# A change to a kernel

A Trainium2 kernel in Tile. Each change is traced through the code before it is run; then its result is given, and at the end why.

## The inputs

From the reference program:

~~~python
D_MODEL = 1024
BATCH = 1
SEQ = 256
DEPTH = 2
GRID_W = 64
CTX_LEN = 256
W_CONV = D_MODEL
W_LRU = D_MODEL
W_EVEN = W_CONV + W_LRU
N_LRU_HEADS = 8
LRU_HEAD_DIM = W_LRU // N_LRU_HEADS
CONV_WIDTH = 31
CONV_PAD = (15, 15)
SHORT_CONV_WIDTH = 4
SHORT_CONV_PAD = (2, 1)
LRU_C = 8.0
W_POOL = 2 * D_MODEL
POOL_WINDOWS = (2, 4, 8, 16)
N_POOL_GROUPS = len(POOL_WINDOWS)
POOL_GROUP_DIM = W_POOL // N_POOL_GROUPS
N_EVEN = (DEPTH + 1) // 2
N_ODD = DEPTH // 2
RMS_EPS = 1e-6
LN_EPS = 1e-5
DEPTH_2 = 1
A_HEADS = 4
A_DK = 128
A_DV = 128
A_KW = A_HEADS * A_DK
A_VW = A_HEADS * A_DV
A_CHUNK = 64
B_GROUPS = 4
B_GW = 128
B_W = B_GROUPS * B_GW
B_CHUNK = 2 * GRID_W
D_FF = -(-8 * D_MODEL // (3 * 256)) * 256
N_MOD = 6
EPS = 1e-6
CTX_STATE_COLS = 2 * A_KW + A_VW
IN_COLS = 3 * A_KW + 2 * A_VW + 2 * B_W + 2 * D_MODEL
_drawn_inputs = setup_inputs
def setup_inputs(seed=0):
    out = dict(first_inputs(seed))
    for name, value in second_inputs(seed + 1).items():
        if name != "x":
            out[name + "_2"] = value
    return out
def setup_inputs(seed=0):
    import zlib
    import numpy as np
    out = dict(_drawn_inputs(seed))
    spreads = {}
    factors = {'ev_conv_b': 8.0,
     'ev_ln_g': 5.793,
     'ev_ln_b': 21.59,
     'ev_b_r': 40.606,
     'ev_b_i': 21.451,
     'od_scale': 3.235,
     'ctx_2': 7.93,
     'c_ctx_2': 8.0,
     'b_mod_2': 5.358,
     'g_norm_a_2': 5.222,
     'ln_v_g_2': 8.0,
     'ln_v_b_2': 60.59,
     'b_s_2': 4.482}
    for name, (base, spread) in spreads.items():
        noise = np.random.default_rng([zlib.crc32(name.encode()), seed]).standard_normal(out[name].shape)
        drawn = base * np.exp(spread * noise) if base else spread * noise
        out[name] = __import__('jax').numpy.asarray(drawn.astype(out[name].dtype))
    for name, factor in factors.items():
        out[name] = (out[name] * factor).astype(out[name].dtype)
    return out
~~~

## The kernel

This version passes the check below. Parts that the changes do not touch are left out, as marked.

~~~python
from contextlib import ExitStack
import numpy as np
import concourse.bass as bass
import concourse.tile as tile
from concourse import mybir
F32 = mybir.dt.float32
F32R = mybir.dt.float32r
I32 = mybir.dt.int32
AF = mybir.ActivationFunctionType
ALU = mybir.AluOpType
PSUM = bass.MemoryType.PSUM
LR = 4
LS = 2
NW = 11
MB = (6, 0)
MLATE = 0
TAIL = 400
LSB = 3
FENCE0 = -1
NT2 = 8
EARLY = (1, 1)
NT4 = 11
NUP = 3
CV = [7, 8, 7, 8, 8, 5, 7, 8]
FENCE = -1
DIRECT = ('gv', 'so')
HOLD = ((), (), ())
LATE = [0, 2000, 600, 0]
SW = 512
SW_FROM = 0
START = [('w', 17), ('l', 4), ('x', 0), ('a', 0), ('y', 0), ('k', 0), ('w', 1), ('q', 0), ('w', 4), ('s', 0), ('f', 0), ('z', 0), ('r', 0), ('S', 0), ('a', 1), ('l', 2), ('k', 1), ('Z', 0), ('q', 1), ('f', 1), ('R', 0), ('a', 2), ('l', 2), ('r', 1), ('k', 2), ('q', 2), ('f', 2), ('s', 1), ('z', 1), ('R', 1), ('a', 3), ('l', 2), ('r', 2), ('k', 3), ('S', 1), ('Z', 1), ('q', 3), ('f', 3), ('R', 2), ('a', 4), ('l', 2), ('r', 3), ('k', 4), ('q', 4), ('f', 4), ('s', 2), ('z', 2), ('R', 3), ('a', 5), ('l', 2), ('r', 4), ('k', 5), ('S', 2), ('Z', 2), ('q', 5), ('f', 5), ('R', 4), ('a', 6), ('l', 2), ('r', 5), ('k', 6), ('q', 6), ('f', 6), ('s', 3), ('z', 3), ('R', 5), ('a', 7), ('l', 0), ('r', 6), ('k', 7), ('S', 3), ('Z', 3), ('q', 7), ('f', 7), ('R', 6), ('r', 7), ('R', 7), ('n', 1)]
L0 = [
    ('c', 0), ('glu', 5), ('cv', 3), ('sh', 5), ('d', 0), ('md', 1), ('cv', 5), ('ml', 1), ('glu', 4), ('md', 1),
    ('xb', 0), ('md', 1), ('md', 1), ('glu', 7), ('sh', 4), ('glu', 6), ('gb', 0), ('cv', 4), ('ml', 1), ('xb', 1),
    ('sh', 6), ('ml', 1), ('sh', 7), ('gb', 1), ('cv', 7), ('cv', 6), ('xb', 2), ('rb', 0), ('ml', 1), ('ln', 0),
    ('rb', 1), ('gb', 2), ('lb', 0), ('md', 1), ('xb', 3), ('md', 1), ('rb', 2), ('md', 1), ('gb', 3), ('ga', 1), ('ga', 0),
    ('ml', 1), ('co', 0), ('ml', 1), ('ml', 1), ('rb', 3), ('ml', 1), ('co', 1), ('ga', 2), ('co', 2), ('ra', 0),
    ('ga', 3), ('co', 3), ('ra', 2), ('ra', 1), ('ra', 3),
]
FIRST = [(), (('sh', 0),), (('sh', 1), ('cv', 0)), (('sh', 2), ('cv', 1), ('sh', 3), ('cv', 2))]
L1 = [
    ('u', 0, 0), ('u', 0, 1), ('ml', 1, 0), ('md', 1, 0), ('u', 1, 0), ('gate', 0, 0), ('gate', 1, 0), ('md', 1, 0),
    ('gate', 0, 1), ('grp', 0, 0), ('gate', 1, 1), ('row', 0, 0), ('u', 2, 0), ('u', 1, 1), ('gate', 2, 0),
    ('ml', 1, 0), ('u', 2, 1), ('grp', 1, 0), ('gate', 2, 1), ('row', 1, 1), ('row', 1, 0), ('grp', 2, 0),
    ('row', 0, 1), ('c2', 0, 0), ('u', 3, 0), ('u', 3, 1), ('gate', 3, 0), ('row', 2, 1), ('row', 2, 0),
    ('gate', 3, 1), ('grp', 3, 0), ('row', 3, 0), ('row', 3, 1),
]
L2 = [
    ('vc', 1), ('vc', 0), ('f', 0), ('vt', 1), ('q', 1), ('md', 1), ('md', 1), ('f', 1), ('f', 2), ('md', 1), ('vt', 0),
    ('md', 1), ('md', 1), ('q', 0), ('f', 3), ('so', 0), ('ctx', 0), ('chunk', 0), ('gu', 0),
    ('intra', 0), ('intra', 1), ('gv', 0), ('ctx', 1), ('gv', 1), ('md', 1), ('inter', 0), ('inter', 1),
    ('chunk', 1), ('gu', 1), ('inter', 2), ('fn', 'gu'), ('inter', 4), ('so', 1), ('intra', 3), ('fn', 'gv'),
    ('ga', 0), ('md', 1), ('intra', 2), ('ml', 1), ('sgu', 0), ('inter', 3), ('ga', 1), ('ml', 1), ('ml', 1),
    ('inter', 5), ('inter', 6), ('gb', 0), ('gb', 2), ('ga', 2), ('inter', 7), ('ga', 3), ('ml', 1), ('oa', 0),
    ('gb', 3), ('fn', 'so'), ('gb', 1),
]
L2B = [('p', 0), ('p', 1), ('row', 0), ('p', 2), ('md', 1), ('p', 3), ('row', 1), ('row', 2), ('ml', 1), ('row', 3)]
L3 = [
    ('up', 0), ('up', 1), ('up', 2), ('up', 3), ('up', 4), ('down', 0), ('down', 1), ('up', 5), ('md', 1), ('up', 6),
    ('down', 2), ('up', 7), ('md', 1), ('up', 12), ('md', 1), ('up', 8), ('up', 9), ('up', 10), ('down', 3),
    ('md', 1), ('down', 4), ('up', 11), ('md', 1), ('down', 5), ('up', 20), ('up', 14), ('up', 13), ('up', 15),
    ('up', 16), ('up', 17), ('up', 18), ('down', 8), ('down', 6), ('down', 7), ('up', 19), ('up', 21), ('down', 9),
    ('down', 10),
]
ON_DVE = ('gate1', 'gate2', 'shift3', 'scale3', 'gate3')
LOADS = [('r', 0, 0), ('m', 1, 0), ('r', 0, 1), ('m', 2, 0), ('m', 3, 0), ('r', 1, 0), ('r', 1, 1), ('m', 4, 0), ('r', 2, 0), ('m', 5, 0), ('r', 2, 1), ('m', 6, 0), ('r', 3, 0), ('m', 7, 0), ('r', 3, 1), ('c', 0, 0)]
P = 128
D = 1024
KT = 8
T = 256
NF = 22
H = 4
TD = 12
GS = (0, 1)
VEC = [
    ("c", 8), ("c_ctx", 8), ("c_2", 8), ("c_ctx_2", 8), ("norm_g", 16), ("mod_b", 48),
    ("ev_conv_w", 256), ("taps", 8 * TD), ("ev_conv_b", 8), ("ev_ln_g", 8), ("ev_ln_b", 8), ("ev_sconv_w", 32),
    ("ev_sconv_b", 8), ("ev_b_r", 16), ("ev_b_i", 16), ("ev_lam", 16), ("od_scale", 16),
    ("final_g", 8), ("b_mod_2", 48), ("g_mix_2", 8), ("g_ffn_2", 8), ("lb_gamma_2", 16),
    ("g_norm_a_2", 1), ("g_final_2", 8),
]
VOFF = {}
_o = 0
for _n, _c in VEC:
    VOFF[_n] = (_o, _c)
    _o += _c
NV = _o
C_ID, C_SEL, C_SEL2, C_SEL4, C_MOD, C_CNT, C_MF, C_MB, C_RF = 0, 128, 136, 138, 142, 174, 430, 558, 686
NC = 942
def constants():
    a = np.zeros((P, NC), np.float32)
    a[:, C_ID:C_ID + P] = np.eye(P)
    for j in range(4):
        for i in range(2):
            a[32 * j + i, C_SEL + 2 * j + i] = 1.0
            a[32 * j + i, C_SEL2 + i] = 1.0
            a[32 * j + i, C_SEL4 + 2 * (j % 2) + i] = 1.0
    a[:, C_MOD:C_MOD + 32] = np.arange(P)[:, None] // 4 == np.arange(32)
    t = np.arange(64)
    for g, w in enumerate((2, 4, 8, 16)):
        cnt = np.minimum(t + w // 2, 64) - np.maximum(t - w // 2, 0)
        a[:, C_CNT + 64 * g:C_CNT + 64 * (g + 1)] = 1.0 / cnt
    s = np.arange(P)[:, None]
    u = np.arange(P)[None, :]
    same = (s // 64) == (u // 64)
    a[:, C_MF:C_MF + P] = same & (s <= u)
    a[:, C_MB:C_MB + P] = same & (s >= u)
    q = np.arange(T) % 64
    a[:, C_RF:C_RF + T] = q != 0
    return a
def pack(inp):
    def cols(w, lo, hi):
        return w[:, lo:hi]
    def piece_k8(*parts):
        ws = [p.reshape(KT, P, -1) for p in parts]
        return np.concatenate(ws, axis=2).transpose(1, 0, 2).reshape(P, 2048)
    def piece_rows(w):
        return w.reshape(2, P, D).transpose(1, 0, 2).reshape(P, 2048)
    wp = []
    ev = inp["ev_w_in"][0]
    for r, g in ((0, 0), (0, 1), (1, 0), (1, 1)):
        w = ev[512 * r:512 * (r + 1)]
        w = np.concatenate([w[:, 256 * g:256 * (g + 1)], w[:, D + 256 * g:D + 256 * (g + 1)]], axis=1)
        wp.append(w.reshape(4, P, 512).transpose(1, 0, 2).reshape(P, 2048))
    wr, wi = inp["ev_w_r"][0], inp["ev_w_i"][0]
    gates = np.stack([wr[0], wi[0], wr[1], wi[1]], axis=1).transpose(2, 0, 1, 3).reshape(P, 4, 1024).transpose(1, 0, 2)
    wo = inp["ev_w_out"][0]
    part = {
        "glu": lambda m: piece_k8(ev[:, 128 * m:128 * (m + 1)], ev[:, D + 128 * m:D + 128 * (m + 1)]),
        "xb": lambda m: piece_k8(ev[:, 3 * D + 256 * m:3 * D + 256 * (m + 1)]),
        "gb": lambda m: piece_k8(ev[:, 4 * D + 256 * m:4 * D + 256 * (m + 1)]),
        "ga": lambda m: piece_k8(ev[:, 2 * D + 256 * m:2 * D + 256 * (m + 1)]),
        "ra": lambda m: piece_rows(wo[256 * m:256 * (m + 1)]),
        "rb": lambda m: piece_rows(wo[D + 256 * m:D + 256 * (m + 1)]),
    }
    for name, m in L0:
        if name in part:
            wp.append(part[name](m))
    od = inp["od_w_in"][0]
    oo = inp["od_w_out"][0]
    part = {
        "u": lambda g, j: piece_k8(od[:, 512 * g + 256 * j:512 * g + 256 * (j + 1)]),
        "gate": lambda g, j: piece_k8(od[:, 2048 + 512 * g + 256 * j:2048 + 512 * g + 256 * (j + 1)]),
        "grp": lambda g, j: inp["od_w_grp"][0][g].reshape(4, P, 512).transpose(1, 0, 2).reshape(P, 2048),
        "row": lambda g, j: piece_rows(oo[512 * g + 256 * j:512 * g + 256 * (j + 1)]),
    }
    for name, g, j in L1:
        if name in part:
            wp.append(part[name](g, j))
    w2 = inp["w_in_2"][0]
    col = {"vt": 1024, "q": 1536, "f": 0, "so": 2048, "gu": 2560, "gv": 3072, "ga": 3584, "gb": 4608}
    seen = set()
    for name, m in L2:
        name = "vt" if name == "vc" else name
        if name in col and (name, m) not in seen:
            seen.add((name, m))
            c = col[name] + 256 * m
            wp.append(piece_k8(w2[:, c:c + 256]))
    pa, pb, w_o = inp["w_pa_2"][0], inp["w_pb_2"][0], inp["w_o_2"][0]
    for name, m in L2B:
        if name == "p":
            ws = [w[:, 256 * m:256 * (m + 1)].reshape(4, P, 256) for w in (pa, pb)]
            wp.append(np.concatenate(ws, axis=0).transpose(1, 0, 2).reshape(P, 2048))
        elif name == "row":
            wp.append(piece_rows(w_o[256 * m:256 * (m + 1)]))
    up, dn = inp["w_up_2"][0], inp["w_down_2"][0]
    F = NF * P
    for name, m in L3:
        if name == "up":
            wp.append(piece_k8(up[:, 128 * m:128 * (m + 1)], up[:, F + 128 * m:F + 128 * (m + 1)]))
        elif name == "down":
            wp.append(piece_rows(dn[256 * m:256 * (m + 1)]))
    wp = np.stack(wp)
    mw, mw2 = inp["mod_w"], inp["w_mod_2"][0]
    m0, m1 = mw[0], mw[1]
    first = np.stack([np.concatenate([m0[:, P * k:P * (k + 1)], m0[:, D + P * k:D + P * (k + 1)]], axis=1)
                      for k in range(8)]).reshape(8, KT, P, 256).transpose(0, 2, 1, 3)
    full = lambda *w: np.concatenate(w, axis=1).reshape(8, P, 2048)
    half = lambda w: w.reshape(4, 2, P, D).transpose(0, 2, 1, 3).reshape(4, P, 2048)
    blk = lambda w, i: w[:, D * i:D * (i + 1)]
    mp = np.concatenate([first.reshape(8, P, 2048), full(blk(m0, 2), blk(m1, 0)), half(blk(m1, 1)),
                         half(blk(mw2, 0)), half(blk(mw2, 1)), half(blk(m1, 2).T), *(half(blk(mw2, i).T) for i in range(2, 6))])
    taps = np.concatenate([inp["ev_conv_w"][0], np.zeros((1, D), np.float32)]).reshape(8, 4, 8, 4, 32)
    taps = taps.transpose(4, 1, 2, 0, 3).reshape(P, 256)
    given = {**inp, "ev_conv_w": taps.T, "taps": inp["ev_conv_w"][0][:TD]}
    vec = np.concatenate([np.asarray(given[n]).reshape(-1, P) for n, _ in VEC], axis=0).T
    act = [np.asarray(inp[n][0]).T.reshape(KT, P, T).transpose(1, 0, 2) for n in ("x", "ctx", "ctx_2")]
    rep = lambda a: np.broadcast_to(np.asarray(a).reshape(1, 512), (P, 512))
    tok = np.concatenate([inp["w_s_2"][0].transpose(2, 0, 1).reshape(P, 512), rep(inp["b_s_2"]),
                          rep(inp["ln_v_g_2"]), rep(inp["ln_v_b_2"])], axis=1)
    arr = {"gates": gates, "wp": wp, "mp": mp, "vec": vec, "xT": act[0], "cT": act[1], "c2T": act[2], "tok": tok,
           "cst": constants(), "crow": np.stack([np.asarray(inp[n]).reshape(D) for n in ("c", "c_2")])}
    return {k: np.ascontiguousarray(v) for k, v in arr.items()}
def build(tc, gates, wp, mp, vec, xT, cT, c2T, tok, cst, crow, out, dbg=None):
    nc = tc.nc
    dbg = dbg or {}
    ctx = ExitStack()
    pool = lambda name, bufs=1, **kw: ctx.enter_context(tc.tile_pool(name=name, bufs=bufs, **kw))
    def tap(name, ap):
        if name in dbg:
            nc.sync.dma_start(dbg[name], ap)
    con = pool("con")
    w_p = pool("w", NW)
    wk = pool("wk")
    psum = pool("ps", space=PSUM)
    def t4(name, shape=(P, 4, T), dt=F32):
        return wk.tile(list(shape), dt, name=name, tag="t4", bufs=NT4)
    def t2(name, shape=(P, 512), dt=F32):
        return wk.tile(list(shape), dt, name=name, tag="t2", bufs=NT2)
    def t1(name, shape=(P, T), dt=F32):
        return wk.tile(list(shape), dt, name=name, tag="t1", bufs=5)
    def pair(name, dt=F32):
        return [t4(f"{name}{i}", dt=dt) for i in range(2)]
    HH = con.tile([P, 2, 2, KT, T + 2], F32R, name="hh")
    def h_parts(seq, full=False):
        return [HH[:, i, seq, :, :] if full else HH[:, i, seq, :, 0:T] for i in range(2)]
    def bank(tag, bufs):
        return psum.tile([P, 512], F32, tag=tag, bufs=bufs, name=tag)
    mm_bank = lambda: bank("mm", 2)
    ms_bank = lambda: bank("ms", 2)
    acc_bank = lambda: bank("acc", 4)
    V = con.tile([P, NV], F32, name="V")
    nc.sync.dma_start(V, vec)
    X = con.tile([P, KT, T], F32, name="X")
    nc.sync.dma_start(X, xT)
    C = con.tile([P, C_CNT], F32, name="C")
    def v(name, i=0, n=1):
        o, _ = VOFF[name]
        return V[:, o + i:o + i + n]
    ident = C[:, C_ID:C_ID + P]
    sel = C[:, C_SEL:C_SEL + 8]
    sel2 = C[:, C_SEL2:C_SEL2 + 2]
    sel4 = C[:, C_SEL4:C_SEL4 + 4]
    ones = con.tile([P, P], F32, name="ones")
    nc.vector.memset(ones, 1.0)
    eps6 = con.tile([P, 1], F32, name="eps6")
    nc.vector.memset(eps6, 1e-6)
    eps12 = con.tile([P, 1], F32, name="eps12")
    nc.vector.memset(eps12, 1e-12)
    mhalf = con.tile([P, 2], F32, name="mhalf")
    nc.vector.memset(mhalf, -0.5)
    tables, fence = {}, []
    def order_after(i, before):
        tc.add_manual_dep(i, before.name, mybir.DependencyInfo(mybir.DependencyClass.NoSync, mybir.DependencyReason.DATA),
                          reason="engine order")
    def act(out, in_, func, **kw):
        i = nc.scalar.activation(out, in_, func, **kw).ins
        if "last" in tables:
            order_after(i, tables["last"])
        tables["last"] = i
        return i
    def table(name):
        i = nc.scalar.preload_act_table_set(name).ins
        if "last" in tables:
            order_after(i, tables["last"])
        tables["last"] = i
    def flat(ap):
        return ap.rearrange("p a t -> p (a t)")
    def split(hi, lo, src):
        a = nc.scalar.copy(hi, src).ins
        return a, nc.vector.tensor_tensor(out=lo, in0=src, in1=hi.bitcast(F32), op=ALU.subtract).ins
    npieces = wp.shape[0]
    raws, pieces, taken = [], [], [0]
    def halves(raw, width):
        hi, lo = (w_p.tile([P, 2048], F32R, name="w") for i in range(2))
        for c in range(0, 2048, width):
            c = slice(c, c + width)
            ops = split(hi[:, c], lo[:, c], raw[:, c])
            tables["split"] = ops[0]
            if fence:
                for a, b in zip(ops, fence[-1]):
                    order_after(a, b)
        return hi, lo
    def load_ahead(n_raw, n_split):
        while len(raws) < min(npieces, taken[0] + n_raw):
            r = w_p.tile([P, 2048], F32, name="w")
            nc.sync.dma_start(r, wp[len(raws)])
            raws.append(r)
        while len(pieces) < min(npieces, taken[0] + n_split):
            i = len(pieces)
            pieces.append(halves(raws[i], SW if i > SW_FROM else 2048))
            raws[i] = None
    def start_piece():
        r = w_p.tile([P, 2048], F32, name="w")
        raws.append(None)
        pieces.append(None)
        taken[0] += 1
        return r, wp[taken[0] - 1]
    def piece(last=False):
        load_ahead(LR, LSB if last else LS)
        taken[0] += 1
        p = pieces[taken[0] - 1]
        pieces[taken[0] - 1] = None
        return p
    def cut(pc, **kw):
        (k, n), = kw.items()
        return [w.rearrange(f"p ({k} m) -> p {k} m", **kw) for w in pc]
    def mm3(o, wh, wl, xh, xl, start, stop):
        nc.tensor.matmul(o, wh, xh, start=start, stop=False)
        nc.tensor.matmul(o, wh, xl, start=False, stop=False)
        nc.tensor.matmul(o, wl, xh, start=False, stop=stop)
    def mm_w(o, w, x, at, start, stop):
        if len(w) == 1:
            nc.tensor.matmul(o, w[0][at], x[0], start=start, stop=stop)
        else:
            mm3(o, w[0][at], w[1][at], x[0], x[1], start, stop)
    def mm_cols(o, w, j, h):
        for k in range(KT):
            mm_w(o, w, [x(k) if callable(x) else x[:, k, :] for x in h], np.s_[:, k, 128 * j:128 * (j + 1)], k == 0, k == KT - 1)
    def cols_both(o, w, j):
        for k in range(KT):
            mm_w(o, w, [HH[:, i, :, k, 0:T] for i in range(2)], np.s_[:, k, 128 * j:128 * (j + 1)], k == 0, k == KT - 1)
    def cols_split(pc, name):
        w = cut(pc, k=KT)
        o = []
        for j in range(2):
            b = mm_bank()
            c = np.s_[128 * j:128 * (j + 1)]
            for k in range(KT):
                nc.tensor.matmul(b, w[0][:, k, c], HH[:, :, 0, k, 0:T], start=k == 0, stop=False)
                nc.tensor.matmul(b[:, 0:T], w[1][:, k, c], HH[:, 0, 0, k, 0:T], start=False, stop=k == KT - 1)
            o.append(t1(name))
            nc.scalar.copy(o[j], b[:, T:512])
            nc.vector.tensor_tensor(out=o[j], in0=o[j], in1=b[:, 0:T], op=ALU.add)
        return o
    def cols2(pc, h):
        b = mm_bank()
        w = cut(pc, k=KT)
        for j in range(2):
            mm_cols(b[:, T * j:T * (j + 1)], w, j, h)
        return b
    def toks(o, w, h, s):
        for k in range(KT):
            a, b = h[0][:, k, 128 * s:128 * (s + 1)], h[1][:, k, 128 * s:128 * (s + 1)]
            nc.tensor.matmul(o, a, w[0][:, k, :], start=k == 0, stop=False)
            nc.tensor.matmul(o, a, w[1][:, k, :], start=False, stop=False)
            nc.tensor.matmul(o, b, w[0][:, k, :], start=False, stop=k == KT - 1)
    def mm_rows(banks, pc, x, first, last):
        w = cut(pc, k=2)
        for m in range(8):
            o = banks[m // 2][:, T * (m % 2):T * (m % 2 + 1)]
            for k in range(2):
                mm_w(o, w, x(k), np.s_[:, k, 128 * m:128 * (m + 1)],
                     first and k == 0 and m % 2 == 0, last and k == 1 and m % 2 == 1)
    def acc_of(acc, m):
        return acc[m // 2][:, T * (m % 2):T * (m % 2 + 1)]
    def small(name, n=2):
        return con.tile([P, n], F32, name=name, tag="small", bufs=4)
    def spread(col):
        dg = t1("dg", (P, 2, P))
        nc.vector.tensor_scalar(out=dg[:, 0, :], in0=ident, scalar1=col[:, 0:1], scalar2=None, op0=ALU.mult)
        nc.scalar.activation(dg[:, 1, :], ident, AF.Copy, scale=col[:, 1:2])
        b = ms_bank()
        for i in range(2):
            nc.tensor.matmul(b[:, 128 * i:128 * (i + 1)], ones, dg[:, i, :], start=i == 0, stop=i == 1)
        return b[:, 0:T]
    def rstd_of(ms, n, eps):
        c = small("rs")
        nc.vector.tensor_scalar(out=c, in0=ms, scalar1=1.0 / n, scalar2=eps, op0=ALU.mult, op1=ALU.add)
        nc.gpsimd.tensor_tensor(c, c, mhalf, ALU.pow)
        return spread(c)
    S = con.tile([P, KT, 32], F32, name="S")
    S2 = con.tile([P, KT, 32], F32, name="S2")
    nc.gpsimd.memset(S, 0.0)
    nc.gpsimd.memset(S2, 0.0)
    for s, a, b in ((S, "c", "c_ctx"), (S2, "c_2", "c_ctx_2")):
        act(s[:, :, 0], v(a, 0, 8), AF.Silu)
        act(s[:, :, 1], v(b, 0, 8), AF.Silu)
    warm_bank = [None]
    def warm(n):
        for i in range(n):
            nc.tensor.matmul(warm_bank[0][:, 0:P], ones, ones, start=True, stop=True)
    start_pm = {}
    def mod_load(k, load):
        w = w_p.tile([P, KT, 256], F32, name="w")
        load(w, mp[k].rearrange("p (k m) -> p k m", k=KT))
        start_pm[k] = w
    def mod_part(k):
        w, b = start_pm[k], ms_bank()
        for i in range(2):
            for j in range(4):
                nc.tensor.matmul(b[32 * j:32 * (j + 1), 0:256], S[:, 4 * i + j, :], w[:, 4 * i + j, :], start=i == 0, stop=i == 1)
        start_pm[k] = b
    def mod_row(k):
        b = start_pm[k]
        start_pm[k] = b, t1("row")
        nc.scalar.copy(start_pm[k][1], b[:, 0:256])
    def mod_start(k):
        b, row = start_pm.pop(k)
        pv = b[:, 256:260]
        for i in range(2):
            nc.tensor.matmul(pv[:, 2 * i:2 * (i + 1)], row[:, 128 * i:128 * (i + 1)], sel2, start=True, stop=True)
        two = lambda a: a.to_broadcast([P, 2])
        nc.vector.scalar_tensor_tensor(out=A0[:, k, :], in0=pv[:, 2:4], scalar=v("norm_g", k), in1=two(b1[:, k:k + 1]),
                                       op0=ALU.mult, op1=ALU.add)
        start_pm[k] = pv
    def mod_shift(k):
        nc.vector.tensor_scalar(out=S0[:, k, :], in0=start_pm.pop(k)[:, 0:2], scalar1=v("mod_b", k), scalar2=None, op0=ALU.add)
    md = {}
    def x_vector(block, c, w):
        name, s, bias = block
        if c == 0:
            md[name] = con.tile([P, 8, 1], F32, name=name)
        o = md[name]
        for i in range(2):
            nc.vector.scalar_tensor_tensor(out=w[:, i, :], in0=w[:, i, :], scalar=1.0, in1=s, op0=ALU.mult, op1=ALU.mult,
                                           accum_out=o[:, 2 * c + i, :])
        if c == 3:
            nc.vector.tensor_tensor(out=o[:, :, 0], in0=o[:, :, 0], in1=bias, op=ALU.add)
    crows = [con.tile([P, D], F32, name=f"crow{i}") for i in range(2)]
    def cond_rows():
        for i, r in enumerate(crows):
            c = crow[i:i + 1, :]
            nc.sync.dma_start(r, bass.AP(c.tensor, c.offset, [[0, P], [1, D]]))
            act(r, r, AF.Silu)
    def mod_groups():
        at = 8
        late = yield
        for blocks in ((("gate0", S, v("mod_b", 16, 8)), ("shift1", S, v("mod_b", 24, 8))), (("scale1", S, v("mod_b", 32, 8)),),
                       (("shift2", S2, v("b_mod_2", 0, 8)),), (("scale2", S2, v("b_mod_2", 8, 8)),),
                       (("gate1", crows[0], v("mod_b", 40, 8)),), (("gate2", crows[1], v("b_mod_2", 16, 8)),),
                       (("shift3", crows[1], v("b_mod_2", 24, 8)),), (("scale3", crows[1], v("b_mod_2", 32, 8)),),
                       (("gate3", crows[1], v("b_mod_2", 40, 8)),)):
            nb = len(blocks)
            chunks = 4 * nb
            pm = None
            for c in range(chunks):
                w = w_p.tile([P, 2048], F32, name="w")
                nc.sync.dma_start(w, mp[at])
                at += 1
                here = tc.cur_priority
                tc.cur_priority += late
                if blocks[0][0] in ON_DVE:
                    x_vector(blocks[0], c, w.rearrange("p (k m) -> p k m", k=2))
                    tc.cur_priority = here
                    late = yield
                    continue
                if c == 0:
                    pm = ms_bank()
                for j in range(4):
                    k, s = (c, blocks[j // 2][1]) if nb == 2 else (2 * c + j // 2, blocks[0][1])
                    nc.tensor.matmul(pm[32 * j:32 * (j + 1), :], s[:, k, :], w[:, 512 * j:512 * (j + 1)],
                                     start=c == 0, stop=c == chunks - 1)
                if c == chunks - 1:
                    row = t2("row")
                    nc.scalar.copy(row, pm)
                    pt = ms_bank()
                    n = 4 * nb
                    for b in range(4):
                        nc.tensor.matmul(pt[:, n * b:n * (b + 1)], row[:, 128 * b:128 * (b + 1)], sel if nb == 2 else sel4,
                                         start=True, stop=True)
                    pv = pt[:, 0:4 * n].rearrange("p (b h j i) -> p h b j i", b=4, h=nb, i=2)
                    tc.cur_priority = here + TAIL
                    for h, (name, _, bias) in enumerate(blocks):
                        o = con.tile([P, 8, 2], F32, name=name)
                        for i in range(2):
                            nc.vector.tensor_tensor(out=o[:, :, i].rearrange("p (j b) -> p b j", b=4), in0=pv[:, h, :, :, i],
                                                    in1=bias.rearrange("p (j b) -> p b j", b=4), op=ALU.add)
                        md[name] = o
                tc.cur_priority = here
                late = yield
    mods = mod_groups()
    next(mods)
    def mod_chunks(n, late=0):
        for _ in range(n):
            try:
                mods.send(late)
            except StopIteration:
                return
    def mod_vector(name):
        while name not in md:
            mod_chunks(1)
        return md[name]
    def scale_g(name, g, sc, i):
        a = con.tile([P, 8], F32, name=name)
        nc.vector.scalar_tensor_tensor(out=a, in0=sc[:, :, i], scalar=1.0, in1=g, op0=ALU.add, op1=ALU.mult)
        return a
    def shift_of(name, sc, i):
        a = con.tile([P, 8], F32, name=name)
        nc.vector.tensor_copy(a, sc[:, :, i])
        return a
    def modulate_k(k, xk, rs, a, sh, h):
        t = t1("xa")
        nc.vector.scalar_tensor_tensor(out=t, in0=xk, scalar=a, in1=rs, op0=ALU.mult, op1=ALU.mult)
        a = nc.scalar.activation(h[0][:, k, :], t, AF.Identity, bias=sh).ins
        b = nc.vector.scalar_tensor_tensor(out=h[1][:, k, :], in0=t, scalar=sh, in1=h[0][:, k, :].bitcast(F32),
                                           op0=ALU.add, op1=ALU.subtract).ins
        return a, b
    def modulate(x_ap, rs, a, sh, h):
        for k in range(KT):
            ops = modulate_k(k, x_ap(k), rs, a[:, k:k + 1], sh[:, k:k + 1], h)
            if k == FENCE:
                fence.append(ops)
    def token_sums(sums):
        ms = ms_bank()
        for i in range(2):
            nc.tensor.matmul(ms[:, i:i + 1], sums[:, 128 * i:128 * (i + 1)], ones[:, 0:1], start=i == 0, stop=i == 1)
        return ms
    def sumsq_all(xs):
        sq = pair("xsq")
        sums = sq[0][:, 2, :]
        for i in range(2):
            nc.scalar.activation(sq[i], xs[i], AF.Square)
        for i in range(2):
            nc.vector.tensor_tensor(out=sq[i][:, 0:2, :], in0=sq[i][:, 0:2, :], in1=sq[i][:, 2:4, :], op=ALU.add)
        nc.vector.tensor_tensor(out=sq[0][:, 0:2, :], in0=sq[0][:, 0:2, :], in1=sq[1][:, 0:2, :], op=ALU.add)
        nc.vector.tensor_tensor(out=sums, in0=sq[0][:, 0, :], in1=sq[0][:, 1, :], op=ALU.add)
        return token_sums(sums)
    def shift_columns(h, sh):
        two = lambda a: a[:, :, None].to_broadcast([P, KT, 2])
        nc.vector.tensor_copy(h[0][:, :, T:T + 2], two(sh))
        nc.vector.tensor_tensor(out=h[1][:, :, T:T + 2], in0=two(sh), in1=h[0][:, :, T:T + 2].bitcast(F32), op=ALU.subtract)
    def cols_early(pc, h, rs):
        w = cut(pc, k=KT)
# ... lines 515 to 564 left out
    def plain_sums():
        sums = []
        for i in range(4):
            sq, s1 = t2("sq2", (P, 2, T)), t1("s1")
            nc.scalar.activation(sq, X[:, 2 * i:2 * i + 2, :], AF.Square)
            nc.vector.tensor_tensor(out=s1, in0=sq[:, 0, :], in1=sq[:, 1, :], op=ALU.add)
            if i % 2:
                nc.vector.tensor_tensor(out=s1, in0=s1, in1=sums.pop(), op=ALU.add)
            sums.append(s1)
        ms = ms_bank()
        for i in range(2):
            nc.tensor.matmul(ms[:, 0:T], ones, sums[i], start=i == 0, stop=i == 1)
        return ms
    def rstd_wide(ms, bias):
        r = t1("rs")
        act(r, ms[:, 0:T], AF.Ln, scale=1.0 / D, bias=bias)
        act(r, r, AF.Exp, scale=-0.5)
        return r
    lbm, om, omn, e0, e1 = (con.tile([P, 8], F32, name=n) for n in ("lbm", "om", "omn", "e0", "e1"))
    with ExitStack() as st0:
        lp = st0.enter_context(tc.tile_pool(name="l0", bufs=1))
        ct = pair("ct")
        ctk = lambda k: ct[k // 4][:, k % 4, :]
        b1 = con.tile([P, 8], F32, name="b1")
        nc.vector.scalar_tensor_tensor(out=b1, in0=v("mod_b", 8, 8), scalar=1.0, in1=v("norm_g", 0, 8), op0=ALU.add, op1=ALU.mult)
        A0 = con.tile([P, 8, 2], F32, name="A0")
        S0 = con.tile([P, 8, 2], F32, name="S0")
# ... lines 592 to 602 left out
        def norm_sums():
            norm["ms"] = ms_bank()
            for i in range(4):
                nc.tensor.matmul(norm["ms"][:, 0:T], ones, sq[i // 2][:, i % 2, :], start=i == 0, stop=i == 3)
        pcs = {}
        in_order = []
        def load(out, in_):
            i = nc.sync.dma_start(out, in_).ins
            if in_order:
                order_after(i, in_order[-1])
            in_order.append(i)
        def rows_in(s, g):
            if s % 2 == 0:
                pcs["raw", g] = start_piece()
                pcs[s // 2, g] = [pcs["raw", g][0]]
            raw, src = pcs["raw", g]
            c = slice(1024 * (s % 2), 1024 * (s % 2) + 1024)
            load(raw[:, c], src[:, c])
        def context_in(i, j):
            for i in range(2):
                load(ct[i], cT[:, 4 * i:4 * i + 4, :])
        def context():
            rs = rstd_of(norm["ctx"][:, 0:2], D, 1e-6)
            for k in range(KT):
                modulate_k(k, ctk(k), rs, A0[:, k, 1:2], S0[:, k, 1:2], hc)
        def features(k):
            t = t1("xa")
            nc.vector.scalar_tensor_tensor(out=t, in0=X[:, k, :], scalar=A0[:, k, 0:1], in1=rsx, op0=ALU.mult, op1=ALU.mult)
            mod_shift(k)
            nc.scalar.activation(hx[0][:, k, :], t, AF.Identity, bias=S0[:, k, 0:1])
            tables["low"] = nc.vector.scalar_tensor_tensor(out=hx[1][:, k, :], in0=t, scalar=S0[:, k, 0:1],
                                                           in1=hx[0][:, k, :].bitcast(F32), op0=ALU.add, op1=ALU.subtract).ins
        def half_piece(s, g, low):
            if s % 2 == 0 and not low:
                pcs[s // 2, g] += [w_p.tile([P, 2048], F32R, name="w") for i in range(2)]
            raw, hi, lo = pcs[s // 2, g]
            width = 512 if (s, g) == (0, 0) else 1024
            for c in range(1024 * (s % 2), 1024 * (s % 2) + 1024, width):
                c = slice(c, c + width)
                if low:
                    tables["low"] = nc.vector.tensor_tensor(out=lo[:, c], in0=raw[:, c], in1=hi[:, c].bitcast(F32),
                                                            op=ALU.subtract).ins
                else:
                    nc.scalar.copy(hi[:, c], raw[:, c])
        def rows(k, g):
            w = cut(pcs[k // 4, g][1:], k=4)
            for wp_, hp in ((0, 0), (0, 1), (1, 0)):
                for i in range(4):
                    nc.tensor.matmul(acc_of(acc[g], i), w[wp_][:, k % 4, 128 * i:128 * (i + 1)], hx[hp][:, k, :],
                                     start=k == 0 and i % 2 == 0 and wp_ + hp == 0, stop=k == KT - 1 and i % 2 == 1 and wp_ == 1)
# ... lines 653 to 687 left out
        sp = con.tile([P, 16], F32, name="sp")
        spn = con.tile([P, 16], F32, name="spn")
# ... lines 690 to 722 left out
        UW = 284 - U0
        ups = [lp.tile([P, 287], F32, name=f"up{i}") for i in range(NUP)]
# ... lines 725 to 727 left out
        def parts(src):
            r = t2("yh", dt=F32R), t2("yl", dt=F32R)
            split(*r, src)
            return [a.rearrange("p (k t) -> p k t", k=2) for a in r]
        def glu(m, a, g):
            sg = t1("sg")
            first = act(sg, g, AF.Tanh, scale=0.5)
            up = up_of[m] = ups[len(up_of) % NUP]
            last = nc.vector.scalar_tensor_tensor(out=up[:, 15:15 + T], in0=sg, scalar=1.0, in1=a, op0=ALU.add, op1=ALU.mult)
            return first, last.ins
        def shift(m):
            up = up_of[m]
            four = fours[m] = lp.tile([P, 4, UW], F32, name="four", tag="four", bufs=2)
            for i in range(4):
                u = up[32 * i:32 * (i + 1), U0:U0 + UW]
                nc.sync.dma_start(four[:, i, :], bass.AP(u.tensor, u.offset, [list(u.ap[0]), [1, 4], [1, UW]]))
# ... lines 744 to 765 left out
        def side_bank():
            return mm_bank() if rows_begun else acc_bank()
# ... lines 768 to 773 left out
        def glu_piece(m):
            b = cols2(piece(), hx)
            glu(m, b[:, 0:T], b[:, T:512])
        lru = {}
        def lru_in(m):
# ... lines 779 to 801 left out
            for q in range(2):
# ... lines 803 to 811 left out
                for d in range(2):
                    for w, (dst, bn) in enumerate(((rt, "ev_b_r"), (it, "ev_b_i"))):
                        g = side_bank()
                        o = (4 * q + 2 * d + w) * 128
                        mm_w(g, gw, up_, np.s_[:, o:o + 128], True, True)
                        act(dst[:, d, :], g, AF.Tanh, scale=0.5, bias=v(bn, 8 * d + h))
                for d in range(2):
# ... lines 819 to 851 left out
        def conv_norm():
            half = [cv[i // 2][:, 2 * (i % 2):2 * (i % 2) + 2, :] for i in range(4)]
            s4, s1 = t2("s4", (P, 2, T)), t1("s1")
            nc.vector.tensor_tensor(out=s4, in0=half[0], in1=half[1], op=ALU.add)
            for i in (2, 3):
                nc.vector.tensor_tensor(out=s4, in0=s4, in1=half[i], op=ALU.add)
            nc.vector.tensor_tensor(out=s1, in0=s4[:, 0, :], in1=s4[:, 1, :], op=ALU.add)
            mu = ms_bank()
            nc.tensor.matmul(mu[:, 0:T], ones, s1, start=True, stop=True)
            va = ms_bank()
            for i in range(4):
                nc.vector.scalar_tensor_tensor(out=half[i], in0=mu[:, None, 0:T].to_broadcast([P, 2, T]), scalar=-1.0 / D, in1=half[i],
                                               op0=ALU.mult, op1=ALU.add)
                sq, s1 = t2("sq4", (P, 2, T)), t1("s1")
                nc.scalar.activation(sq, half[i], AF.Square)
                nc.vector.tensor_tensor(out=s1, in0=sq[:, 0, :], in1=sq[:, 1, :], op=ALU.add)
                for j in range(2):
# ... lines 869 to 871 left out
        def conv_root(va):
            rsl = t1("rsl")
            nc.scalar.copy(rsl, rstd_of(va[:, 0:2], D, 1e-5))
            return rsl
        gas, conv_y = {}, {}
        def ga_piece(m):
            gas[m] = t2("sa", (P, 2, T))
            act(flat(gas[m]), cols2(piece(), hx), AF.Silu)
        def conv_out(m, rsl):
            ln = t2("ln", (P, 2, T))
            nc.vector.tensor_tensor(out=ln, in0=cv[m // 2][:, 2 * (m % 2):2 * (m % 2) + 2, :],
                                    in1=rsl[:, None, :].to_broadcast([P, 2, T]), op=ALU.mult)
            for q in range(2):
                k = 2 * m + q
                act(ln[:, q, :], ln[:, q, :], AF.Silu, scale=v("ev_ln_g", k), bias=v("ev_ln_b", k))
            nc.vector.tensor_tensor(out=ln, in0=ln, in1=gas[m], op=ALU.mult)
            return parts(flat(ln))
        for name, m in L0:
            if name == "md":
                mod_chunks(m)
            elif name == "ml":
# ... lines 893 to 913 left out
            else:
# ... lines 915 to 919 left out
                rows += 1
        scale1, shift1 = scale_g("a1", v("norm_g", 8, 8), mod_vector("scale1"), 0), shift_of("s1", mod_vector("shift1"), 0)
        early = h_parts(1, True) if EARLY[0] else None
        if early:
            shift_columns(early, shift1)
        table("natural_log_exp_and_others")
        ms = residual(acc, mod_vector("gate0")[:, :, 0], hold=HOLD[0], early=early and (scale1, early))
        tap("x1", X)
        with tc.high_priority():
            rs1 = rstd_wide(ms, eps6)
    with ExitStack() as st1:
        lp = st1.enter_context(tc.tile_pool(name="l1", bufs=1))
        hx = h_parts(0)
        with tc.high_priority():
            modulate(lambda k: X[:, k, :], rs1, scale1, shift1, hx)
        mod_chunks(MB[0])
        PW = 79
        cnts = lp.tile([P, C_MF - C_CNT], F32, name="cnts")
        nc.gpsimd.dma_start(cnts, cst[:, C_CNT:C_MF])
        bp = [lp.tile([P, 8, PW], F32, name=f"bp{i}") for i in range(2)]
# ... lines 940 to 942 left out
        dd_, sg_, z_, rows = {}, {}, {}, [0]
        first = [early]
        def pool_in(g, j):
            if j == 0:
                dd_[g] = t4("dh", dt=F32R), t4("dl", dt=F32R)
            dh, dl = dd_[g]
            u = bp[j][:, :, 8:72]
            if first[0]:
                for i, (t, c) in enumerate(cols_early(piece(), first.pop(), rs1)):
                    nc.scalar.activation(u[:, 4 * i:4 * i + 4, :], t.rearrange("p (r t) -> p r t", t=64), AF.Identity, bias=c)
                first.append(None)
            else:
                nc.scalar.copy(u, cols2(piece(), hx).rearrange("p (r t) -> p r t", t=64))
            src = bp[j]
            for lev in range(g + 1):
# ... lines 958 to 960 left out
                dst = lp.tile([P, 8, PW], F32, name="bx", tag=f"bx{lev % 2}")
# ... lines 962 to 969 left out
        def pool_gate(g, j):
            if j == 0:
                sg_[g] = t4("sg1")
            if first[0]:
                for i, (t, c) in enumerate(cols_early(piece(), first.pop(), rs1)):
                    act(sg_[g][:, 2 * j + i, :], t, AF.Silu, bias=c)
                first.append(None)
            else:
                act(flat(sg_[g][:, 2 * j:2 * j + 2, :]), cols2(piece(), hx), AF.Silu)
# ... lines 979 to 995 left out
        def pool_rows(g, j):
            zh, zl = z_[g]
            if not acc:
                acc.extend(acc_bank() for i in range(4))
            rows[0] += 1
            mm_rows(acc, piece(rows[0] == 8), lambda k: (zh[:, 2 * j + k, :], zl[:, 2 * j + k, :]), rows[0] == 1, rows[0] == 8)
        def second_context():
            c2 = pair("c2")
            for i in range(2):
                nc.gpsimd.dma_start(c2[i], c2T[:, 4 * i:4 * i + 4, :])
            c2k = lambda k: c2[k // 4][:, k % 4, :]
            ms = sumsq_all(c2)
            rsc = rstd_of(ms[:, 0:2], D, 1e-6)
            ac2 = scale_g("ac2", v("g_mix_2", 0, 8), mod_vector("scale2"), 1)
            hc = h_parts(1)
            modulate(c2k, rsc, ac2, shift_of("sc2", mod_vector("shift2"), 1), hc)
            return hc
        for name, g, j in L1:
# ... lines 1014 to 1023 left out
            else:
                mod_chunks(g, MLATE if name == "ml" else 0)
        fgA = scale_g("ax2", v("g_mix_2", 0, 8), mod_vector("scale2"), 0)
        nc.vector.tensor_tensor(out=fgA, in0=fgA, in1=v("final_g", 0, 8), op=ALU.mult)
        fg2 = con.tile([P, KT], F32, name="fg2")
        half = con.tile([P, KT], F32, name="half")
        nc.vector.memset(half, 0.5)
        nc.vector.tensor_tensor(out=fg2, in0=v("final_g", 0, 8), in1=v("final_g", 0, 8), op=ALU.mult)
        nc.vector.tensor_scalar(out=fg2, in0=fg2, scalar1=1e-6, scalar2=None, op0=ALU.add)
        nc.gpsimd.tensor_tensor(fg2, fg2, half, ALU.pow)
        table("natural_log_exp_and_others")
        ms = residual(acc, mod_vector("gate1")[:, :, 0], fg2, HOLD[1])
        mod_chunks(MB[1])
        tap("x2", X)
# ... lines 1038 to 1041 left out
        with tc.high_priority():
            modulate(lambda k: X[:, k, :], rs3, fgA, shift_of("sx2", mod_vector("shift2"), 0), hx)
        for k in range(KT):
            nc.vector.scalar_tensor_tensor(out=X[:, k, :], in0=X[:, k, :], scalar=v("final_g", k), in1=rs2,
                                           op0=ALU.mult, op1=ALU.mult)
        tap("x3", X)
    with ExitStack() as st2:
        lp = st2.enter_context(tc.tile_pool(name="l2", bufs=1))
        tk = lp.tile([P, 2048], F32, name="tk")
        nc.gpsimd.dma_start(tk, tok)
        masks = lp.tile([P, NC - C_MF], F32, name="masks")
# ... lines 1053 to 1055 left out
        def values(m, dst, h):
            if m not in held:
                held[m] = cut(piece(), k=KT)
            b = mm_bank()
            for s in range(2):
                toks(b[:, T * s:T * (s + 1)], held[m], h, s)
            nc.scalar.copy(dst[:, :, T * m:T * (m + 1)], b.rearrange("p (a t) -> p a t", a=2))
        def forget(d, m):
            if m == 0:
                hg[d] = [t4("kx"), t4("lx"), t4("kc"), t4("lc")]
            kx, lx, kc, lc = hg[d]
            w = cut(piece(), k=KT)
            for q in range(2):
                h = 2 * m + q
                b = mm_bank()
                cols_both(b, w, q)
                for kk, o in ((kc, T), (kx, 0)):
                    act(kk[:, h, :], b[:, o:o + T], AF.Tanh, scale=0.5)
        def forget_log(d, which):
            kk, ll = hg[d][2:4] if which else hg[d][0:2]
            if not lnexp:
                table("natural_log_exp_and_others")
                lnexp.append(1)
            for h in range(H):
                i = 4 * d + h
                act(ll[:, h, :], kk[:, h, :], AF.Ln, scale=om[:, i:i + 1], bias=lbm[:, i:i + 1])
                nc.vector.tensor_scalar(out=kk[:, h, :], in0=kk[:, h, :], scalar1=omn[:, i:i + 1],
                                        scalar2=om[:, i:i + 1], op0=ALU.mult, op1=ALU.add)
        def transposed(src, name):
            r = []
            for s in range(2):
                tb = ms_bank()
                for h in range(H):
                    nc.tensor.transpose(tb[:, 128 * h:128 * (h + 1)], src[:, h, 128 * s:128 * (s + 1)], ident)
                r.append(t2(name))
                nc.scalar.copy(r[s], tb)
            return r
# ... lines 1093 to 1114 left out
        def chunk_in(d):
# ... lines 1116 to 1122 left out
            mid = con.tile([P, 16, 1], F32, name="mid", tag="mid")
            nc.vector.tensor_scalar(out=mid, in0=bl, scalar1=0.5, scalar2=None, op0=ALU.mult)
            dec = con.tile([P, 16], F32, name="dec", tag="dec", bufs=2)
            act(dec, bl[:, :, 0], AF.Exp)
            em = con.tile([P, 16, 1], F32, name="em", tag="em")
# ... lines 1128 to 1173 left out
        def gate_raw(name, m):
            if name in ("so", "gu") and "hch" not in raw2:
                raw2["hch"] = w_p.tile([P, 2, 4, T], F32, name="w")
            if m == 0:
                if name == "gv":
                    raw2[name] = crows[0].rearrange("p (a t) -> p a t", a=2)
                elif name in ("so", "gu"):
                    raw2[name] = raw2["hch"][:, 0 if name == "so" else 1, :, :]
# ... lines 1182 to 1201 left out
        def gate_fn(name):
            if name not in DIRECT:
                act(flat(raw2[name]), flat(raw2[name]), fns[name])
# ... lines 1205 to 1219 left out
        def sgu():
            gv, gu = raw2["gv"], raw2["gu"]
            for n in range(2):
                g = gv[:, n, :]
                bs = con.tile([P, 6], F32, name="bs", tag="bs")
                bm = con.tile([P, 2], F32, name="bm", tag="bm")
                rv = con.tile([P, 1], F32, name="rv", tag="rv")
# ... lines 1227 to 1242 left out
        steps = {"vc": lambda m: values(m, vc, hc), "vt": lambda m: values(m, vt, hx),
                 "q": lambda m: nc.scalar.copy(flat(qt[:, 2 * m:2 * m + 2, :]), cols2(piece(), hx)),
                 "f": lambda i: forget(i // 2, i % 2), "ctx": ctx_state, "chunk": chunk_in,
                 "intra": lambda i: intra(i // 2, i % 2), "inter": lambda i: inter(i // 4, i % 4),
                 "oa": lambda m: out_a(), "sgu": lambda m: sgu(), "md": mod_chunks, "fn": gate_fn, "ml": lambda m: mod_chunks(m, MLATE)}
        oT = oah = None
        for name, m in L2:
# ... lines 1250 to 1261 left out
        for name, m in L2B:
            if name in ("md", "ml"):
                mod_chunks(m, MLATE if name == "ml" else 0)
            elif name == "p":
# ... lines 1266 to 1282 left out
        gate2 = con.tile([P, 8], F32, name="gate2h")
        nc.vector.tensor_scalar(out=gate2, in0=mod_vector("gate2")[:, :, 0], scalar1=0.5, scalar2=None, op0=ALU.mult)
        scale3, shift3 = scale_g("a4", v("g_ffn_2", 0, 8), mod_vector("scale3"), 0), shift_of("s4", mod_vector("shift3"), 0)
        early = h_parts(1, True) if EARLY[1] else None
        if early:
            shift_columns(early, shift3)
        table("natural_log_exp_and_others")
        ms = residual(acc, gate2, hold=HOLD[2], early=early and (scale3, early))
        tap("x4", X)
        with tc.high_priority():
            rs4 = rstd_wide(ms, eps6)
    hx = h_parts(0)
    with tc.high_priority():
        modulate(lambda k: X[:, k, :], rs4, scale3, shift3, hx)
    acc = []
    ff = {}
    for name, m in L3:
        if name in ("md", "ml"):
            mod_chunks(m, MLATE if name == "ml" else 0)
        elif name == "up":
# ... lines 1303 to 1320 left out
    table("natural_log_exp_and_others")
    ms = residual(acc, mod_vector("gate3")[:, :, 0])
    with tc.high_priority():
        rs5 = rstd_wide(ms, eps6)
# ... lines 1325 to 1335 left out
def kernel(**inputs):
    import concourse.bacc as bacc
    from concourse.bass_utils import run_bass_kernel_spmd
    inp = {k: np.asarray(a) for k, a in inputs.items()}
    arrays = pack(inp)
    nc = bacc.Bacc("TRN2", target_bir_lowering=False, num_devices=1, dynamic_dma_scratch_size=2048)
    args = {}
    feed = {}
    for name, a in arrays.items():
        feed[f"in_{name}"] = a
        args[name] = nc.dram_tensor(f"in_{name}", a.shape, mybir.dt.from_np(a.dtype), kind="ExternalInput").ap()
    args["out"] = nc.dram_tensor("out_0", (P, KT, T), F32, kind="ExternalOutput").ap()
# ... lines 1348 to 1350 left out
    got = r.results[0]["out_0"]
    return got.transpose(2, 1, 0).reshape(1, T, D)
~~~

## The check

Each version is built for the chip and then run in the instruction-level simulator with its race detector on. The run must end, and the outputs must be finite and agree with the reference within bounds. A version can fail by a data race, a semaphore race, a deadlock, NaN or inf, wrong values, a read of memory that it has not written, or a refusal by the build. The simulator fills memory that was never written with NaN and refuses most reads of bytes that still belong to an earlier tile. Tile gives a tile its slot at its first write; tiles of one tag take their slots in the order in which the code first writes them, while other ready work may be reordered; a deadlock over slots is found when the kernel is built.

## Change 1, to the kernel above

~~~diff
--- before.py
+++ after.py
@@ -62,7 +62,7 @@
     ('up', 16), ('up', 17), ('up', 18), ('down', 8), ('down', 6), ('down', 7), ('up', 19), ('up', 21), ('down', 9),
     ('down', 10),
 ]
-ON_DVE = ('gate1', 'gate2', 'shift3', 'scale3', 'gate3')
+ON_DVE = ('scale1', 'gate0', 'gate1', 'gate2', 'shift3', 'scale3', 'gate3')
 LOADS = [('r', 0, 0), ('m', 1, 0), ('r', 0, 1), ('m', 2, 0), ('m', 3, 0), ('r', 1, 0), ('r', 1, 1), ('m', 4, 0), ('r', 2, 0), ('m', 5, 0), ('r', 2, 1), ('m', 6, 0), ('r', 3, 0), ('m', 7, 0), ('r', 3, 1), ('c', 0, 0)]
 P = 128
 D = 1024
@@ -175,11 +175,10 @@
     m0, m1 = mw[0], mw[1]
     first = np.stack([np.concatenate([m0[:, P * k:P * (k + 1)], m0[:, D + P * k:D + P * (k + 1)]], axis=1)
                       for k in range(8)]).reshape(8, KT, P, 256).transpose(0, 2, 1, 3)
-    full = lambda *w: np.concatenate(w, axis=1).reshape(8, P, 2048)
     half = lambda w: w.reshape(4, 2, P, D).transpose(0, 2, 1, 3).reshape(4, P, 2048)
     blk = lambda w, i: w[:, D * i:D * (i + 1)]
-    mp = np.concatenate([first.reshape(8, P, 2048), full(blk(m0, 2), blk(m1, 0)), half(blk(m1, 1)),
-                         half(blk(mw2, 0)), half(blk(mw2, 1)), half(blk(m1, 2).T), *(half(blk(mw2, i).T) for i in range(2, 6))])
+    mp = np.concatenate([first.reshape(8, P, 2048), half(blk(m1, 0)), half(blk(mw2, 0)), half(blk(m1, 1).T),
+                         half(blk(m0, 2).T), half(blk(mw2, 1)), half(blk(m1, 2).T), *(half(blk(mw2, i).T) for i in range(2, 6))])
     taps = np.concatenate([inp["ev_conv_w"][0], np.zeros((1, D), np.float32)]).reshape(8, 4, 8, 4, 32)
     taps = taps.transpose(4, 1, 2, 0, 3).reshape(P, 256)
     given = {**inp, "ev_conv_w": taps.T, "taps": inp["ev_conv_w"][0][:TD]}
@@ -400,13 +399,15 @@
     def x_vector(block, c, w):
         name, s, bias = block
         if c == 0:
-            md[name] = con.tile([P, 8, 1], F32, name=name)
-        o = md[name]
+            sums[name] = con.tile([P, 8, 1], F32, name=name)
+        o = sums[name]
         for i in range(2):
             nc.vector.scalar_tensor_tensor(out=w[:, i, :], in0=w[:, i, :], scalar=1.0, in1=s, op0=ALU.mult, op1=ALU.mult,
                                            accum_out=o[:, 2 * c + i, :])
         if c == 3:
             nc.vector.tensor_tensor(out=o[:, :, 0], in0=o[:, :, 0], in1=bias, op=ALU.add)
+            md[name] = o
+    sums = {}
     crows = [con.tile([P, D], F32, name=f"crow{i}") for i in range(2)]
     def cond_rows():
         for i, r in enumerate(crows):
@@ -416,8 +417,8 @@
     def mod_groups():
         at = 8
         late = yield
-        for blocks in ((("gate0", S, v("mod_b", 16, 8)), ("shift1", S, v("mod_b", 24, 8))), (("scale1", S, v("mod_b", 32, 8)),),
-                       (("shift2", S2, v("b_mod_2", 0, 8)),), (("scale2", S2, v("b_mod_2", 8, 8)),),
+        for blocks in ((("shift1", S, v("mod_b", 24, 8)),), (("shift2", S2, v("b_mod_2", 0, 8)),),
+                       (("scale1", crows[0], v("mod_b", 32, 8)),), (("gate0", crows[0], v("mod_b", 16, 8)),), (("scale2", S2, v("b_mod_2", 8, 8)),),
                        (("gate1", crows[0], v("mod_b", 40, 8)),), (("gate2", crows[1], v("b_mod_2", 16, 8)),),
                        (("shift3", crows[1], v("b_mod_2", 24, 8)),), (("scale3", crows[1], v("b_mod_2", 32, 8)),),
                        (("gate3", crows[1], v("b_mod_2", 40, 8)),)):
~~~

### Trace

1. The hunks, in order.
- `ON_DVE` gains `'scale1'` and `'gate0'`, so their chunks take the `x_vector` branch. No `ms` bank and no `t2` row is used for them.
- `pack` loses `full` and rebuilds `mp` in a new block order, with transposed blocks for `m1` 1 and `m0` 2.
- `x_vector` accumulates in `sums[name]` and sets `md[name] = o` only at `c == 3`. A dict `sums` is created after it.
- `mod_groups` has ten single-block groups in the order shift1, shift2, scale1, gate0, scale2, gate1, gate2, shift3, scale3, gate3. scale1 and gate0 read `crows[0]`.

2. Does `mp` still hold the number of pieces that `at` walks? Before: 8 first pieces, 8 from `full`, then eight `half` blocks of 4, which is 48. After: 8, then `half` of m1:0, mw2:0, m1:1ᵀ, m0:2ᵀ, mw2:1, m1:2ᵀ, and mw2:2..5ᵀ. That is ten blocks of 4, so 48 again. The groups take 4 chunks each: 40 chunks from `at = 8`, last index 47. In bounds.

3. Does each group meet its own block? Pieces 8–11 are m1:0, the layer-1 shift, for shift1. Pieces 12–15 are mw2:0 for shift2, 16–19 m1:1ᵀ for scale1, 20–23 m0:2ᵀ for gate0, 24–27 mw2:1 for scale2, 28–31 m1:2ᵀ for gate1. The remaining four follow as before. Biases: `mod_b` has 48 columns, with layer 0 at 0/8/16 and layer 1 at 24/32/40. shift1 uses 24, scale1 32, gate0 16. They match.

4. The shift1 group, now with nb = 1. `half` reshapes to (4, 2, P, D), so piece c holds input rows `(2c+i)*128 + p` and, for i = 0 and 1, 1024 columns each. In the matmul, `k, s = (2 * c + j // 2, blocks[0][1])` and `w[:, 512*j:512*(j+1)]`. For c = 0, j = 3: k = 1, second half of the columns of row block 1. For c = 3, j = 2: k = 7, first half. The four 32-row strips of `pm` are then folded by `sel4`, which adds strips of equal `j % 2`. With n = 4, `pt[:, 4b:4b+4]` is viewed as (b, h=1, j=2, i=2), and output column `j*4+b` covers 512j + 128b. This is the arithmetic that scale1 used before, and it yields a [P, 8, 2] tile. `shift_of("s1", ..., 0)` reads its column 0.

5. scale1 and gate0 on the vector engine. `half(blk.T)` piece c has partition p, index i: output column `(2c+i)*128+p`, with the 1024 input weights along the free axis. `scalar_tensor_tensor` multiplies by `crows[0]` and sums into `o[:, 2*c+i, :]`. For c = 0 that fills slots 0 and 1, for c = 2 slots 4 and 5, for c = 3 slots 6 and 7; the bias add follows over all 8. `crows[0]` comes from row 0 of `crow`, which is `c`, after Silu, broadcast over all partitions by `[[0, P], [1, D]]`. `S[:, :, 0]` is Silu of the same `c`, so the value is the one needed. All operands are fp32 in SBUF and start at partition 0, hence in one quadrant.

6. Do readers accept a [P, 8, 1] tile? `scale_g("a1", ..., mod_vector("scale1"), 0)` reads `sc[:, :, 0]`; `mod_vector("gate0")[:, :, 0]` also reads index 0. Index 1 is read of scale2 and shift2 only, and both stay on `S2` with two columns. The shapes fit.

7. How many chunks run in L0? By rows of the `L0` list, `md`/`ml` give 3, 3, 2, 3 and 4, which is 15. So shift1 is chunks 0–3, shift2 4–7, scale1 8–11, and gate0 has 12–14 done. `mod_vector("scale1")` and `mod_vector("shift1")` return at once. `mod_vector("gate0")` finds no key, because `md[name]` now waits for `c == 3`, and pulls chunk 15. With the old immediate key, the residual would have taken three quarters of a gate. The `sums` edit closes that.

8. Is `sums` bound when called? The closure reads it at call time; the dict is made well before `mod_chunks` runs. Printed functions that use the name (`plain_sums`, `sumsq_all`, `token_sums`) hold it locally. No printed line of `build` itself rebinds it; the omitted lines are not guessed.

9. PSUM tag `ms`, two slots. Old `pm` stayed open over chunks 0–7. New `pm` closes at chunk 3, takes `pt`, and a second `pm` opens at chunk 4 and closes at 7. All eight lie before `('ln', 0)`, where `conv_norm` takes `mu` and `va`, so no `pm` is open then. After that chunks 8–15 need no bank, whereas before scale1 and part of shift2 did. At the residual the old code had a shift2 `pm` open; now none is. In L1, MB[0] = 6 pulls chunks 16–21: scale2 whole, then two of gate1. An open `pm` spans no new bank user. Each extra `row` is freed by its four matmuls, so no cycle over `t2` appears.

10. Tag `w`: one tile per chunk as before, 40 in all. Release now waits for two vector instructions instead of four matmuls for eight chunks. These need only `w`, `crows[0]` and the sums, none of which needs a later `w` tile in printed code.

11. Is `crows[0]` written before chunk 8? Its writer is `cond_rows`, whose call is in omitted lines. In the old order gate1 started at chunk 20; 15 chunks ran in L0 and `mod_chunks(MB[0])` took 15–20. The printed lines between the end of L0 and that call hold no `cond_rows`, so the call lies in or before L0, apart from an omitted helper. The new first use is the ninth `md`/`ml`, the `('md', 1)` after `('lb', 0)`. A call later in the L0 loop, say near the Silu of `ga`, would leave chunk 8 reading unwritten bytes. Printed code does not settle it. The order places shift2, needed late, ahead of scale1, which fits a wait for `crows`; this remains the open point.

12. Later reuse: `raw2["gv"] = crows[0].rearrange(...)` writes the row in L2. gate1, the last user of `crows[0]`, is forced by `mod_vector("gate1")` at the end of L1. The new users are earlier still, and the tile dependencies order reads before that write.

13. Weighing: layout, biases, counts, the early-key hazard and banks all close. The riskiest new access is the read of `crows[0]` in chunk 8; the counting in step 11 bounds the call to L0 or before but does not fix its place in it. If it came late, the failure would be a read of unwritten memory. The forecast is a pass.

Verdict before the run: it passes the check (chance of passing: 77 in 100).

### Result

The version passed the check. It also gave the right result on a Trainium2 chip.

## Why change 1 passed

A near version read memory that it had not written, or went out of bounds:

~~~text
RuntimeError: Attempt to read data for sbuf tensor gate0_2594 (id: 271) accessed memory that's uninitialized
~~~

From that version to this one:

~~~diff
--- before.py
+++ after.py
@@ -400,6 +400,6 @@
         name, s, bias = block
         if c == 0:
-            md[name] = con.tile([P, 8, 1], F32, name=name)
-        o = md[name]
+            sums[name] = con.tile([P, 8, 1], F32, name=name)
+        o = sums[name]
         for i in range(2):
             nc.vector.scalar_tensor_tensor(out=w[:, i, :], in0=w[:, i, :], scalar=1.0, in1=s, op0=ALU.mult, op1=ALU.mult,
@@ -407,4 +407,6 @@
         if c == 3:
             nc.vector.tensor_tensor(out=o[:, :, 0], in0=o[:, :, 0], in1=bias, op=ALU.add)
+            md[name] = o
+    sums = {}
     crows = [con.tile([P, D], F32, name=f"crow{i}") for i in range(2)]
     def cond_rows():
~~~

The weakest place is the hand-over of `gate0` at the end of L0. The `md` and `ml` entries of `L0` come to 15 chunks. shift1 takes 0–3, shift2 4–7 and scale1 8–11, so `gate0` has had only 12–14: slots 0–5 of its eight are summed, slots 6 and 7 are unwritten, and the bias is not added.

`mod_vector` decides by `while name not in md`. This version files the tile under `sums[name]` and sets `md[name] = o` only inside `if c == 3:`. The key is therefore missing, `mod_chunks(1)` pulls chunk 15, and `residual` is given a finished vector.

The near version made the `md` entry at `c == 0`. The loop then returned at once with the tile three quarters summed. Its message names `gate0` as uninitialized; the pair is likely `residual` reading the last two columns, as the message names no reader.

In the kernel before the change, `gate0` was filed only after its eight chunks closed, and all eight ran among the 15. The vectors already on that path must have been complete at their `mod_vector` calls, since that kernel passed. The rule comes from the code: presence in `md` means complete. Blocks, biases and shapes of the moved groups also match.

The trace in hindsight. The forecast was right. Step 7 decided it: it counted 15 chunks, found `gate0` with three of four, and named the early key as the hazard that `sums` removes, which is what the near run shows.

Step 9 is false where it says "Each extra `row`": there is none. The groups that make a `row` fall from four to three, and two finish within the 15 chunks of L0 both before and after. The conclusion stands.

Step 11 rested on the left-out call of `cond_rows`. The pass settles that `crows[0]` was written before chunk 8 reads it. Steps 6 and 8 also leaned on left-out lines being harmless, and the pass agrees.

To carry over. When groups of a chunked generator are reordered, count how many chunks have run at each point that asks for a result by its key, and check that the key is set only after the last chunk, not when the tile is made.
